# A change to a kernel

A Trainium2 kernel in raw Bass. Each change is traced through the code before it is run; then its result is given, and at the end why.

## The inputs

From the reference program:

~~~python
D_MODEL = 1024
BATCH = 1
SEQ = 2048
DEPTH = 1
N_MIXERS = 4
BLOCK = 128
EPS = 1e-6
SB_HEADS = 16
SB_HEAD_DIM = D_MODEL // SB_HEADS
SB_WIDTH = SB_HEADS * SB_HEAD_DIM
GM_WIDTH = 2 * D_MODEL
GM_CHUNK = 128
GM_GROUPS = 16
CV_WIDTH = 2 * D_MODEL
CV_KERNEL = 31
FX_HEADS = 16
FX_HEAD_DIM = D_MODEL // FX_HEADS
FX_WIDTH = FX_HEADS * FX_HEAD_DIM
kernel_name = "hybrid_sb_gmlp_conv_fox_trunk"
_drawn_inputs = setup_inputs
def setup_inputs(seed: int = 0) -> dict:
    key = jax.random.key(seed)
    ks = iter(jax.random.split(key, 32))
    nA, nB, nC, nD = _layer_counts()
    f32 = jnp.float32
    def nrm(shape, scale):
        return jax.random.normal(next(ks), shape, f32) * scale
    def gain(n, width):
        return 1.0 + nrm((n, width), 0.02)
    d_in = D_MODEL ** -0.5
    return {
        "x": nrm((BATCH, SEQ, D_MODEL), 1.0),
        "a_norm": gain(nA, D_MODEL),
        "a_w_in": nrm((nA, D_MODEL, 4 * SB_WIDTH), d_in),
        "a_w_out": nrm((nA, SB_WIDTH, D_MODEL), SB_WIDTH ** -0.5),
        "b_norm": gain(nB, D_MODEL),
        "b_w_in": nrm((nB, D_MODEL, 3 * GM_WIDTH), d_in),
        "b_v_ln_g": gain(nB, GM_WIDTH),
        "b_v_ln_b": nrm((nB, GM_WIDTH), 0.02),
        "b_w_s": nrm((nB, GM_GROUPS, GM_CHUNK, GM_CHUNK), GM_CHUNK ** -0.5),
        "b_b_s": 1.0 + nrm((nB, GM_GROUPS, GM_CHUNK), 0.1),
        "b_w_out": nrm((nB, GM_WIDTH, D_MODEL), GM_WIDTH ** -0.5),
        "c_norm": gain(nC, D_MODEL),
        "c_w_in": nrm((nC, D_MODEL, 3 * CV_WIDTH), d_in),
        "c_conv_w": nrm((nC, CV_KERNEL, CV_WIDTH), CV_KERNEL ** -0.5),
        "c_conv_b": nrm((nC, CV_WIDTH), 0.02),
        "c_ln_g": gain(nC, CV_WIDTH),
        "c_ln_b": nrm((nC, CV_WIDTH), 0.02),
        "c_w_out": nrm((nC, CV_WIDTH, D_MODEL), CV_WIDTH ** -0.5),
        "d_norm": gain(nD, D_MODEL),
        "d_w_in": nrm((nD, D_MODEL, 4 * FX_WIDTH + FX_HEADS), d_in),
        "d_b_f": 3.0 + nrm((nD, FX_HEADS), 0.5),
        "d_w_out": nrm((nD, FX_WIDTH, D_MODEL), FX_WIDTH ** -0.5),
        "final_norm": 1.0 + nrm((D_MODEL,), 0.02),
    }
def setup_inputs(seed=0):
    import zlib
    import numpy as np
    out = dict(_drawn_inputs(seed))
    spreads = {}
    factors = {'a_norm': 4.658, 'final_norm': 2.825}
    for name, (base, spread) in spreads.items():
        noise = np.random.default_rng([zlib.crc32(name.encode()), seed]).standard_normal(out[name].shape)
        drawn = base * np.exp(spread * noise) if base else spread * noise
        out[name] = __import__('jax').numpy.asarray(drawn.astype(out[name].dtype))
    for name, factor in factors.items():
        out[name] = (out[name] * factor).astype(out[name].dtype)
    return out
~~~

## The kernel

This version passes the check below. Parts that the changes do not touch are left out, as marked.

~~~python
import concourse.bass as bass
from concourse import mybir
from contextlib import ExitStack
F32 = mybir.dt.float32
F32R = mybir.dt.float32r
BF16 = mybir.dt.bfloat16
ALU = mybir.AluOpType
ACT = mybir.ActivationFunctionType
P = 128
S = 2048
D = 1024
H = 16
DH = D // H
KT = D // P
NB = S // P
CH = 512
NC = S // CH
CB = CH // P
EPS = 1e-6
Z_SCALE = DH ** -0.5
HD = D // 2
HH = H // 2
GB = 2
GT = GB * P
SCRATCH = 1024
KB = 1024
AT_IDENT = SCRATCH + 128
AT_HT_HI = AT_IDENT + 512
AT_HT_LO = AT_HT_HI + 64 * KB
BASE = AT_HT_LO + 64 * KB
AT_W = [(BASE + 8 * KB * b, BASE + 8 * KB * b + 4 * KB) for b in range(2)]
AT_Y = BASE + 16 * KB
AT_Q = [BASE + 86 * KB, BASE + 92 * KB]
AT_U = BASE + 32 * KB
AT_RT = BASE + 56 * KB
AT_DV = BASE + 72 * KB
AT_PAIR = BASE + 80 * KB
AT_OST = BASE + 82 * KB
AT_MADE = [BASE + at * KB for at in (84, 85, 91)]
AT_MASK = BASE + 88 * KB
AT_VT = BASE + 90 * KB
AT_SMALL = AT_VT + 512
AT_WV = [(BASE, BASE + 16 * KB), (BASE + 32 * KB, BASE + 48 * KB)]
AT_XT = [BASE + 64 * KB, BASE + 68 * KB, BASE + 72 * KB]
AT_XROW = [BASE + 76 * KB, BASE + 84 * KB]
AT_VST = BASE + 80 * KB
AT_JUNK = BASE + 92 * KB
AT_VFIRST = AT_U + 16 * KB
AT_WSTAGE = [(BASE + a * KB, BASE + b * KB) for a, b in ((16, 24), (20, 28), (84, 76))]
RW = len(AT_WSTAGE)
AT_WO_HI = AT_HT_HI
AT_WO_LO = AT_HT_LO
AT_SLOT = [(AT_HT_HI + 32 * KB, AT_HT_HI + 40 * KB, AT_HT_LO + 32 * KB),
           (AT_HT_HI + 48 * KB, AT_HT_HI + 56 * KB, AT_HT_LO + 48 * KB)]
AT_SLOT += [(BASE + at * KB, BASE + (at + 8) * KB, BASE + (at + 16) * KB) for at in (0, 24, 48)]
AT_XAGAIN = [AT_HT_LO + 40 * KB, AT_HT_LO + 44 * KB, BASE + 72 * KB, BASE + 76 * KB]
AT_NORM_ROW = AT_HT_LO + 56 * KB
AT_JUNK2 = AT_HT_LO + 60 * KB
AT_STAT2 = AT_HT_LO + 62 * KB
def place(nc, name, shape, dt, offset):
    return nc.alloc_sbuf_tensor_at(name, shape, dt, offset=offset)
def as_f32(ap):
    return ap.bitcast(F32)
QPM = 3 * KT
LAST_G = KT - 2
def column_tiles():
    tiles = []
    for i in range(KT):
        tiles += [("k", i), ("q", i)]
        if i >= 2:
            tiles.append(("g", i - 2))
    return tiles + [("g", i) for i in range(LAST_G, KT)]
def projection_groups():
    number = {tile: n for n, tile in enumerate(TILES)}
    order = []
    for i in range(KT):
        k, q = number["k", i], number["q", i]
        if i == 0:
            order += [(k, 0), (q, 0), (k, 1), (k, 2), (k, 3), (q, 1), (q, 2), (q, 3)]
        else:
            order += [(tile, c) for tile in (k, q) for c in range(NC)]
        if i >= 2:
            order += [(number["g", i - 2], c) for c in range(NC)]
    first, last = number["g", LAST_G], number["g", KT - 1]
    order += [(first, 2), (first, 0), (first, 1), (last, 2), (last, 0), (last, 1), (first, 3), (last, 3)]
    return [(t, 2 * c + f) for t, c in order for f in range(2)]
TILES = column_tiles()
GROUPS = projection_groups()
NT = len(TILES)
NG = len(GROUPS)
GROUP_OF = {(TILES[t][0], TILES[t][1], c // 2): g for g, (t, c) in enumerate(GROUPS)}
FIRST_G = [min(g for g, (t, _) in enumerate(GROUPS) if t == n) for n in range(NT)]
FINAL_G = [max(g for g, (t, _) in enumerate(GROUPS) if t == n) for n in range(NT)]
def high_stores(g, parity):
    return sum(16 for n in range(parity, g + 1, 2) if TILES[GROUPS[n][0]][0] != "g")
def low_stores(g, parity):
    return 16 * len(range(parity, g + 1, 2))
def column_tile_index(tile):
    kind, pair = tile
    return {"q": 0, "k": KT, "g": 2 * KT}[kind] + pair
STEPS = [(h, c, j, r) for h in range(H) for c in range(NC) for j in range(c, NC) for r in range(CB)]
HS = len(STEPS) // H
NS = len(STEPS)
PAIR = 2
NU = NS // CB
LEAD = 2
RU, RO = 3, 1
HALF = P // 2
GW = CH // 2
LEAD_SCORES = LEAD * CB
TURN_AFTER = 4
WARM = 9
BEFORE = 10
AHEAD = {-2: (BEFORE, BEFORE + 1), -1: (BEFORE + 2, BEFORE + 3)}
FIRST = BEFORE + 4
BEHIND = 30
SWITCH = 4
def score_cols(m):
    _, c, j, r = STEPS[m]
    return r * P if j == c else 0
def sigma_block(m):
    _, c, j, r = STEPS[m]
    return CB - 1 - r if j == c else r
def turn_width(m):
    _, c, j, _ = STEPS[m]
    return (sigma_block(m) + 1) * P if j == c else CH
def blocks_of_pair(p):
    return (turn_width(PAIR * p) + turn_width(PAIR * p + 1)) // P
STREAM = (NG - FIRST) * QPM
STREAM_HALVES = 2 * (NU - 4)
SCAN_COLUMN, LOW_COLUMN = 5.8, 2.3
def spare_columns(h):
    s, p = h // 2, h
    low = blocks_of_pair(p) * P
    scans = [CH - score_cols(m) for m in range(PAIR * h + LEAD_SCORES - PAIR, PAIR * h + LEAD_SCORES) if m < NS]
    scored = [CH - score_cols(m) for m in range(PAIR * h + LEAD_SCORES, PAIR * h + LEAD_SCORES + PAIR) if m < NS]
    weighed = 2 * blocks_of_pair(max(p - 1, 0)) * P
    return SCAN_COLUMN * sum(scans) + LOW_COLUMN * low - low - weighed - 1.5 * sum(scored)
def limits():
    spare = [spare_columns(h) / (GW + 10) for h in range(STREAM_HALVES)]
    more = (STREAM + BEHIND - sum(spare)) / STREAM_HALVES
    upto, total = [0], 0.0
    for h in range(2 * NU):
        total += spare[h] + more if h < STREAM_HALVES else 0
        upto.append(max(upto[-1], min(round(total), STREAM + BEHIND)))
    return upto
UPTO = limits()
FINISHED = {}
for g in range(FIRST, NG):
    at = (g - FIRST + 1) * QPM + BEHIND
    FINISHED.setdefault(min(h for h in range(2 * NU) if UPTO[h + 1] >= at), []).append(g)
DONE = [-LEAD_SCORES - 1] * BEFORE + [CB * s + CB - 1 for s in sorted(AHEAD) for _ in AHEAD[s]]
DONE += [PAIR * h + 1 for h in sorted(FINISHED) for _ in FINISHED[h]]
LOAD_W = {DONE[FINAL_G[t - 2]] + 1: t for t in range(2, NT)}
LAG = {n: 5 if n < 0 else 9 for n in LOAD_W}
HI_W = {n + LAG[n]: t for n, t in LOAD_W.items()}
PARTS = 4
WO_FROM = [DONE[GROUP_OF["g", KT - 1, c]] + 1 for c in range(2)]
WO_AT = {WO_FROM[k // (KT // 2)] + k % (KT // 2): k for k in range(KT)}
WO_HIGH_AT = {WO_FROM[k // (KT // 2)] + 6 + k // (KT // 2) + 2 * (k % (KT // 2)): k for k in range(KT)}
def each_head(offsets):
    return {max(HS * h + at, -LEAD_SCORES): (h, j) for h in range(H) for j, at in enumerate(offsets) if h or j > 1}
PAIR_LOAD = each_head((-36, -24, -14, -2))
PAIR_DIF = each_head((-32, -20, -12, 0))
PAIR_HI = each_head((-28, -18, -6, 2))
PAIR_LO = each_head((-26, -16, -4, 4))
TG = S // GT
OUTM = GB * 2 * QPM
RG = len(AT_SLOT)
RX = len(AT_XAGAIN)
SHORT_FROM = DONE[GROUP_OF["g", KT - 1, 2]] + 1
LAST_K_FROM = NS - HS + 5 * CB + 1
REST_FROM = DONE[NG - 1] + 1
PIECE = 2
PIECES = KT // PIECE
PIECE_STEP = [SHORT_FROM + 8, SHORT_FROM + 11, SHORT_FROM + 14, LAST_K_FROM + 4] + [REST_FROM + at for at in (6, 7, 8, 10)]
LAST_PIECE_STEP = PIECE_STEP[-1] + 8
SUM_AT = {n: i for i, n in enumerate(PIECE_STEP)}
GATE_AT = {n + 4: i for i, n in enumerate(PIECE_STEP)}
HIGH_AT = {n + 8: i for i, n in enumerate(PIECE_STEP)}
OUT_SLOT = NU - 2
LAST_SLOT = LAST_PIECE_STEP // CB
def chunk_end(u):
    h, c, j, _ = STEPS[CB * u]
    return NC * h + c if j == NC - 1 else None
def blocks_before(m):
    return turn_width(m - 1) // P if m % PAIR else 0
def inside(u):
    return 0 <= u < NU
CHAIN = 5
def rms_chain(nc, dve, chain, count, mean_sq, root, recip, tmp):
    def link(ins):
        nonlocal count
        ins.then_inc(chain, 1)
        count = count + 1
        dve.wait_ge(chain, count)
    link(nc.vector.reciprocal(recip, root))
    link(nc.vector.tensor_tensor(tmp, recip, recip, ALU.mult))
    link(nc.vector.tensor_tensor(tmp, tmp, mean_sq, ALU.mult))
    link(nc.vector.tensor_scalar(tmp, tmp, -0.5, 1.5, ALU.mult, ALU.add))
    link(nc.vector.tensor_tensor(recip, recip, tmp, ALU.mult))
    return count
def all_stages(nc, x, xT, a_norm, w_v, w_qkg, w_out, wo_low_parts, v_dram, qk_hi, qk_lo, g_dram, o_hi, o_lo,
                         final_norm, out):
    with ExitStack() as ctx:
        def sem(name):
            return ctx.enter_context(nc.semaphore(name))
        def sems(name, count):
            return [sem(f"{name}{n}") for n in range(count)]
        ident = place(nc, "ident", [P, P], F32, AT_IDENT)
        hT_hi = place(nc, "hT_hi", [P, NC, KT, CH], F32R, AT_HT_HI)
        hT_lo = place(nc, "hT_lo", [P, NC, KT, CH], F32R, AT_HT_LO)
        wv_hi = [place(nc, f"wv_hi{f}", [P, KT, HD], F32R, AT_WV[f][0]) for f in range(2)]
        wv_lo = [place(nc, f"wv_lo{f}", [P, KT, HD], F32R, AT_WV[f][1]) for f in range(2)]
        wv_raw = [place(nc, f"wv_raw{f}", [P, KT, HD], F32, AT_WV[f][1]) for f in range(2)]
        xt = [place(nc, f"x_T{n}", [P, KT, P], F32, at) for n, at in enumerate(AT_XT)]
        xrow = [place(nc, f"x_rows{n}", [P, D], F32, at) for n, at in enumerate(AT_XROW)]
        vst = [place(nc, f"v_stage{n}", [P, HD], F32, AT_VST + 2 * KB * n) for n in range(2)]
        va = place(nc, "v_here", [P, CB, DH], F32, AT_PAIR)
        vb = place(nc, "v_next", [P, CB, DH], F32, AT_PAIR + KB)
        junk = place(nc, "square_junk", [P, D], BF16, AT_JUNK)
        norm_col = place(nc, "a_norm_col", [P, KT], F32, AT_SMALL)
        stat = place(nc, "stat", [P, NB, 4], F32, AT_SMALL + 32)
        scale = place(nc, "token_scale", [P, NB], F32, AT_SMALL + 32 + 256)
        zeros = place(nc, "zeros", [H, DH], F32, AT_SMALL + 352)
        none = place(nc, "zeros_first", [H, DH], F32, AT_SMALL + 608)
        v_first = place(nc, "v_first_rows", [NB, D], F32, AT_VFIRST)
        w_hi = [place(nc, f"w_hi{b}", [P, KT, P], F32R, AT_W[b][0]) for b in range(2)]
        w_lo = [place(nc, f"w_lo{b}", [P, KT, P], F32R, AT_W[b][1]) for b in range(2)]
        w_raw = [place(nc, f"w_raw{b}", [P, KT, P], F32, AT_W[b][1]) for b in range(2)]
        made = [place(nc, f"made{n}", [P, GW], F32R, at) for n, at in enumerate(AT_MADE)]
        k_hi = place(nc, "k_hi_twice", [P, S], F32R, AT_Y)
        k_lo = place(nc, "k_lo_twice", [P, S], F32R, AT_Y + 8 * KB)
        q_hi = [place(nc, f"q_hi{n}", [P, CH // 2], F32R, at) for n, at in enumerate(AT_Q)]
        q_lo = [place(nc, f"q_lo{n}", [P, CH // 2], F32R, at + KB) for n, at in enumerate(AT_Q)]
        dv_head = place(nc, "dv_head", [P, NB, P], F32R, AT_DV)
        u_t = [[place(nc, f"u{n}_{r}", [P, CH], F32, AT_U + 2 * KB * (CB * n + r)) for r in range(CB)] for n in range(RU)]
        rt_hi = [place(nc, f"r_turned_hi{n}", [P, PAIR * CH], F32R, AT_RT + 8 * KB * n) for n in range(2)]
        rt_lo = [place(nc, f"r_turned_lo{n}", [P, PAIR * CH], F32R, AT_RT + 8 * KB * n + 4 * KB) for n in range(2)]
        o_st = [place(nc, f"o_stage{n}", [P, CH], F32, AT_OST + 2 * KB * n) for n in range(RO)]
        unbroken = place(nc, "unbroken", [P, CH], F32, AT_MASK)
        vT = place(nc, "v_first_T", [P, KT, NB], F32, AT_VT)
        wo_hi = place(nc, "wo_hi", [P, KT, D], F32R, AT_WO_HI)
        wo_raw = place(nc, "wo_raw", [P, KT, D], F32, AT_WO_HI)
        wo_lo = place(nc, "wo_lo", [P, KT, D], F32R, AT_WO_LO)
        stage_raw = [place(nc, f"w_out_raw{n}", [P, D], F32, at[0]) for n, at in enumerate(AT_WSTAGE)]
        stage_lo = [place(nc, f"w_out_lo{n}", [P, D], F32R, at[1]) for n, at in enumerate(AT_WSTAGE)]
        stage_hi = [place(nc, f"w_out_hi{n}", [P, D], F32R, at[1]) for n, at in enumerate(AT_WSTAGE)]
        oa = [place(nc, f"o_part_hi{n}", [P, KT, GT], F32, at[0]) for n, at in enumerate(AT_SLOT)]
        ob = [place(nc, f"o_part_lo{n}", [P, KT, GT], F32, at[1]) for n, at in enumerate(AT_SLOT)]
        gt = [place(nc, f"gate{n}", [P, KT, GT], F32, at[2]) for n, at in enumerate(AT_SLOT)]
        m_hi = [place(nc, f"gated_hi{n}", [P, KT, GT], F32R, at[1]) for n, at in enumerate(AT_SLOT)]
        m_lo = [place(nc, f"gated_lo{n}", [P, KT, GT], F32R, at[2]) for n, at in enumerate(AT_SLOT)]
        xy = [place(nc, f"x_again{n}", [P, D], F32, at) for n, at in enumerate(AT_XAGAIN)]
        norm_row = place(nc, "final_norm_row", [P, D], F32, AT_NORM_ROW)
        junk2 = place(nc, "square_junk2", [P, D], BF16, AT_JUNK2)
        stat2 = place(nc, "stat2", [P, RX, 4], F32, AT_STAT2)
        last_sums = place(nc, "last_block_sums", [P, 4], F32, AT_STAT2 + 128)
        def pb(name):
            return ctx.enter_context(nc.psum_tensor(name, [P, CH], F32))
        z_ps = [pb(f"z_ps{n}") for n in range(3)]
        turn_ps = ctx.enter_context(nc.psum_tensor("turn_ps", [P, 2, CH], F32))
        t_ps = [turn_ps[:, 0, :], turn_ps[:, 1, :], pb("group_ps0"), pb("group_ps1")]
        g_ps = [z_ps[2], t_ps[2], t_ps[3]]
        o_ps = pb("o_ps")
        p_ps = z_ps[1:]
        early_ps = p_ps + t_ps[:2]
        row_ps = [z_ps[0]] + t_ps[:3]
        v_ps = p_ps + [t_ps[3], o_ps]
        y_ps = [p_ps, t_ps[:2], t_ps[2:], [z_ps[0], o_ps]]
        s_ident = sem("ident_ready")
        s_norm = sem("norm_col_loaded")
        s_x = sems("x_loaded", 2)
        s_xT = sems("xT_loaded", 3)
        s_xTq = [sems(f"xT{b}_quarter_loaded", 4) for b in range(2)]
        s_wnormed = sem("w_raw_times_norm")
        s_wvraw = [sems("wv0_raw_loaded", KT), sems("wv1_raw_loaded", 4)]
        s_wvhi = sem("wv_hi_ready")
        s_wvlo = sem("wv_lo_ready")
        s_sumsq = sem("sum_squares_ready")
        s_mean = sem("mean_square_ready")
        s_root = sem("root_ready")
        s_chain = sem("rms_chain")
        s_row = sem("scale_turned")
        s_scaled = sem("xT_scaled")
        s_qhi = sem("first_quarters_hi_ready")
        s_qlo = sem("first_quarters_lo_ready")
        s_xThalf = sem("xT2_first_half_loaded")
        s_halfhi = sem("third_block_first_half_hi_ready")
        s_halflo = sem("third_block_first_half_lo_ready")
        s_hhi = sem("hT_hi_ready")
        s_hlo = sem("hT_lo_ready")
        s_v = sem("v_ready")
        s_vst = sem("v_evacuated")
        s_vout = sems("v_stored", 2)
        s_zero = sem("zero_row_ready")
        s_zrow = sem("zero_row_stored")
        s_va = sem("v_pair_loaded")
        s_dif = sem("dv_ready")
        s_dhi = sem("dv_hi_ready")
        s_dlo = sem("dv_lo_ready")
        s_vfirst = sem("v_first_loaded")
        s_vturned = sem("v_first_turned")
        s_vT = sem("v_first_ready")
        s_wraw = sems("w_raw_loaded", 2)
# ... lines 306 to 361 left out
        LAST = NB - 1
        LAST_PARTS = [slice(0, CH), slice(CH, CH + CH // 2), slice(CH + CH // 2, D)]
        def block_of(s):
            return s // CB, slice((s % CB) * P, (s % CB + 1) * P)
        def piece_ks(i):
            k = i % PIECES * PIECE
            return slice(k, k + PIECE)
        def y_banks(n):
            return y_ps[max(n - 1, 0) % len(y_ps)]
        last_banks = y_banks(LAST) + [y_banks(LAST - 3)[0]]
        def half(f):
            return slice(f * KT // 2, (f + 1) * KT // 2)
        def quarter(q):
            return slice(2 * q, 2 * q + 2)
        def loads_of_xT(n):
            return n // 3 + (1 if n % 3 == 2 else 0)
        def v_stored(eng, v):
            eng.wait_ge(s_vout[v % 2], sum(32 if n % NB else 16 for n in range(v % 2, v + 1, 2)))
        def turned(p):
            return turn_ps[:, :, 0:blocks_of_pair(p) * HALF].rearrange("p half (t n) -> p half t n", n=HALF)
        def by_halves(tile, p):
            return tile[:, 0:blocks_of_pair(p) * P].rearrange("p (t half n) -> p half t n", half=2, n=HALF)
        def made_hi(g):
            return made[2 * g % 3]
        def made_lo(g):
            return made[(2 * g + 1) % 3]
        def highs_stored(eng, g):
            for parity in range(2):
                if high_stores(g, parity):
                    eng.wait_ge(s_ghi[parity], high_stores(g, parity))
        def lows_stored(eng, g):
            for parity in range(2):
                eng.wait_ge(s_gst[parity], low_stores(g, parity))
        def diagonal(u):
            return STEPS[CB * u][1] == STEPS[CB * u][2]
        def score_bank(m):
            return z_ps[m % 2][:, 0:CH - score_cols(m)]
        def bank_of(g):
            if g < BEFORE:
                return early_ps[g % 4]
            if g < FIRST:
                return t_ps[g - BEFORE]
            return g_ps[(g - FIRST) % 3]
        def finished(h):
            return FINISHED.get(h, [])
        def dv_free(eng, h, j):
            if h and j < NC - 1:
                eng.wait_ge(s_dvused, (NC - 1) * (h - 1) + j + 1)
            if h and j == NC - 1:
                eng.wait_ge(s_o, NC * h)
        with nc.Block() as block:
            @block.sync
            def _(sp):
                def load_x(s):
                    if s >= 2:
                        sp.wait_ge(s_sumsq, s - 1)
                    sp.dma_start(xrow[s % 2][:], x[s * P:(s + 1) * P, :]).then_inc(s_x[s % 2], 16)
                def load_xT(n):
                    if n >= 3:
                        sp.wait_ge(s_hlo, n - 2)
                    sp.dma_start(xt[n % 3][:], xT[n % NB]).then_inc(s_xT[n % 3], 16)
                def load_first(b, q):
                    sp.dma_start(xt[b][:, quarter(q), :], xT[b][:, quarter(q), :]).then_inc(s_xTq[b][q], 16)
                def load_wv_first(k):
                    sp.dma_start(wv_raw[0][:, k, :], w_v[0, :, k, :]).then_inc(s_wvraw[0][k], 16)
                def load_wv_second(q):
                    sp.dma_start(wv_raw[1][:, quarter(q), :], w_v[1, :, quarter(q), :]).then_inc(s_wvraw[1][q], 16)
# ... lines 429 to 435 left out
                def load_w(t):
                    if t >= 2:
                        sp.wait_ge(s_p, FINAL_G[t - 2] + 1)
                    sp.dma_start(w_raw[t % 2][:], w_qkg[column_tile_index(TILES[t])]).then_inc(s_wraw[t % 2], 16)
                def load_out_weight(k):
                    if k == 0:
                        sp.wait_ge(s_sumsq, NB)
                    if k >= RW:
                        sp.wait_ge(s_wost[k % RW], 16 * (k // RW))
                    sp.dma_start(stage_raw[k % RW][:], w_out[k * P:(k + 1) * P, :]).then_inc(s_woraw[k % RW], 16)
                def store_out_weight(k):
                    rows = slice(k * P, (k + 1) * P)
                    sp.wait_ge(s_wolo, k + 1)
                    sp.dma_start(wo_low_parts[rows, :], as_f32(stage_lo[k % RW][:])).then_inc(s_wost[k % RW], 16)
                def out_weights_stored(k):
                    for n in range(RW):
                        sp.wait_ge(s_wost[n], 16 * len(range(n, k + 1, RW)))
                def load_k(h, j):
                    highs_stored(sp, GROUP_OF["k", h // 2, j])
# ... lines 455 to 473 left out
                def chunk_stored(c):
                    sp.wait_ge(s_oout[c % RO], 32 * ((NC * (H - 1) + c) // RO + 1))
                def load_group(t, k, loaded):
                    rows, cols = slice(k.start * P, k.stop * P), slice(t * GT, (t + 1) * GT)
                    for tile, src in ((oa, o_hi), (ob, o_lo), (gt, g_dram)):
                        sp.dma_start(tile[t % RG][:, k, :], src[rows, cols].rearrange("(k p) t -> p k t", p=P)).then_inc(loaded, 16)
                def load_xy(b):
                    if b >= RX:
                        sp.wait_ge(s_stored[b % RX], 16 * (b // RX))
                    sp.dma_start(xy[b % RX][:], x[b * P:(b + 1) * P, :]).then_inc(s_xy[b % RX], 16)
# ... lines 484 to 611 left out
                                        pattern=[[-1, P]], channel_multiplier=1).then_inc(s_ident, 1)
                nc.gpsimd.memset(unbroken[:], 1.0).then_inc(s_const, 1)
                pool.wait_ge(s_const, 1)
                nc.gpsimd.affine_select(out=unbroken[:], in_=unbroken[:], compare_op=ALU.is_ge, fill=0.0, base=0,
                                        pattern=[[-1, CH]], channel_multiplier=1).then_inc(s_const, 1)
                def weight_normed(t, ks):
                    if ks.start == 0:
                        pool.wait_ge(s_wraw[t % 2], 16 * (t // 2 + 1))
                    for k in ks:
                        last = nc.gpsimd.tensor_scalar(w_raw[t % 2][:, k, :], w_raw[t % 2][:, k, :], norm_col[:, k:k + 1], None, ALU.mult)
                    if ks.stop == KT:
                        last.then_inc(s_wnormed, 1)
                def weight_lo(t, ks):
                    if ks.start == 0:
                        pool.wait_ge(s_whi, t + 1)
                    for k in ks:
                        last = nc.gpsimd.tensor_tensor(w_lo[t % 2][:, k, :], w_raw[t % 2][:, k, :],
                                                       as_f32(w_hi[t % 2][:, k, :]), ALU.subtract)
                    if ks.stop == KT:
                        last.then_inc(s_wlo, 1)
                def dif(h, j):
                    d = NC * h + j
                    pool.wait_ge(s_va, 32 * (d + 1))
                    nc.gpsimd.tensor_tensor(va[:], vb[:], va[:], ALU.subtract).then_inc(s_dif, 1)
                def dv_low(h, j):
                    d = NC * h + j
                    pool.wait_ge(s_dhi, d + 1)
                    blocks = slice(j * CB, (j + 1) * CB)
                    nc.gpsimd.tensor_tensor(dv_head[:, blocks, DH:P], va[:], as_f32(dv_head[:, blocks, 0:DH]),
                                            ALU.subtract).then_inc(s_dlo, 1)
                pool.wait_ge(s_norm, 16)
                for t in range(2):
                    weight_normed(t, range(KT))
                for t in range(2):
                    weight_lo(t, range(KT))
                for j in range(2):
                    dif(0, j)
                    dv_low(0, j)
                for n in range(-LEAD_SCORES, NS):
                    if n in PAIR_DIF:
                        dif(*PAIR_DIF[n])
                    if n in PAIR_LO:
                        dv_low(*PAIR_LO[n])
                    for p in range(PARTS):
                        ks = range(p * KT // PARTS, (p + 1) * KT // PARTS)
                        if n - 1 - p in LOAD_W:
                            weight_normed(LOAD_W[n - 1 - p], ks)
                        if n - 1 - p in HI_W:
                            weight_lo(HI_W[n - 1 - p], ks)
            @block.tensor
            def _(pe):
                def turn_scale(s):
                    c, tok = block_of(s)
                    pe.wait_ge(s_chain, CHAIN * (s + 1))
                    nc.tensor.transpose(row_ps[c][:, tok], scale[:, s:s + 1].to_broadcast([P, P]), ident[:]).then_inc(s_row, 1)
                def products(v, ks):
                    f, (c, tok) = v // NB, block_of(v % NB)
                    for k in ks:
                        for n, (a, b) in enumerate(((hT_hi, wv_hi[f]), (hT_hi, wv_lo[f]), (hT_lo, wv_hi[f]))):
                            last = nc.tensor.matmul(v_ps[v % len(v_ps)][:], a[:, c, k, tok], b[:, k, :],
                                                    start=(k == 0 and n == 0), stop=(k == KT - 1 and n == 2))
                    return last
                pe.wait_ge(s_ident, 2)
                for _ in range(WARM):
                    nc.tensor.matmul(z_ps[0][:, 0:P], ident[:], ident[:], start=True, stop=True)
                for q in range(KT // 2):
                    for v in range(2):
                        if q == KT // 2 - 1:
                            pe.wait_ge(s_hlo, v + 1)
                        else:
                            pe.wait_ge(s_qlo, 2 * q + v + 1)
                        for k in range(2 * q, 2 * q + 2):
                            if v == 0:
                                pe.wait_ge(s_wvlo, k + 1)
                            last = products(v, [k])
                        if q == KT // 2 - 1:
                            last.then_inc(s_v, 1)
                for v in range(2, 2 * NB):
                    if v == 2:
                        pe.wait_ge(s_halflo, 1)
                    elif v < NB:
                        pe.wait_ge(s_hlo, v + 1)
                    if v == NB:
                        pe.wait_ge(s_wvlo, 2 * KT)
                    if v >= len(v_ps):
                        pe.wait_ge(s_vst, v - len(v_ps) + 1)
                    products(v, range(KT // 2))
                    if TURN_AFTER <= v < NB + TURN_AFTER:
                        turn_scale(v - TURN_AFTER)
                    if v == 2:
                        pe.wait_ge(s_hlo, v + 1)
                    products(v, range(KT // 2, KT)).then_inc(s_v, 1)
                def project(g):
                    t, c = GROUPS[g]
                    cols = slice(c % 2 * GW, (c % 2 + 1) * GW)
                    if g == FIRST_G[t]:
                        pe.wait_ge(s_wlo, t + 1)
                    if t < 2:
                        pe.wait_ge(s_hlo, NB + (c // 2 + 1) * CB)
                    for n in range(QPM):
                        k, (a, b) = n // 3, ((w_hi, hT_hi), (w_hi, hT_lo), (w_lo, hT_hi))[n % 3]
                        last = nc.tensor.matmul(bank_of(g)[:, 0:GW], a[t % 2][:, k, :], b[:, c // 2, k, cols],
                                                start=(n == 0), stop=(n == QPM - 1))
                    last.then_inc(s_p, 1)
                def score(m, n):
                    h, c, j, r = STEPS[m]
                    if n == 0:
                        if m >= 2:
                            pe.wait_ge(s_u, m - 1)
                        if r == 0 and c == 0:
                            pe.wait_ge(s_k[j], 64 * (h + 1))
                        if r == 0 and j == c:
                            pe.wait_ge(s_q[c % 2], 64 * (2 * h + c // 2 + 1))
                    a, b = ((q_hi, k_hi), (q_lo, k_hi), (q_hi, k_lo))[n]
                    tau = slice(r // PAIR * P, (r // PAIR + 1) * P)
                    low = r in (1, 2)
                    rows = slice(low * HALF, (low + 1) * HALF)
                    sig = slice(j * CH + score_cols(m), (j + 1) * CH)
                    last = nc.tensor.matmul(score_bank(m), a[c % 2][rows, tau], b[rows, sig], start=(n == 0), stop=(n == 2))
                    if n == 2:
                        last.then_inc(s_z, 1)
                def score_pair(m):
                    for n in range(3):
                        score(m, n)
                        score(m + 1, n)
                def turns(p):
                    if p:
                        pe.wait_ge(s_lo, p)
                    for m in range(PAIR * p, PAIR * p + PAIR):
                        _, c, j, _ = STEPS[m]
                        r = sigma_block(m)
                        for t in range(turn_width(m) // P):
                            lo = t * P if j == c else 0
                            at = (blocks_before(m) + t) * HALF
                            for half in range(2):
                                rows = slice(half * HALF, (half + 1) * HALF)
                                last = nc.tensor.transpose(turn_ps[:, half, at:at + HALF],
                                                           u_t[m // CB % RU][t][rows, r * P - lo:(r + 1) * P - lo], ident[rows, rows])
                    last.then_inc(s_t, 1)
                made_so_far = [0, 0]
                def group_half(low):
                    i = made_so_far[low]
                    made_so_far[low] += 1
                    g, n = FIRST + i // QPM, i % QPM
                    t, c = GROUPS[g]
                    cols = slice(c % 2 * GW, (c % 2 + 1) * GW)
                    if n == 0 and low:
                        pe.wait_ge(s_gu, g - FIRST + 1)
                    if n == 0 and not low:
                        pe.wait_ge(s_plo, g - 2)
                        if g == FIRST_G[t]:
                            pe.wait_ge(s_wlo, t + 1)
                    rows = slice(low * HALF, (low + 1) * HALF)
                    k, (a, b) = n // 3, ((w_hi, hT_hi), (w_hi, hT_lo), (w_lo, hT_hi))[n % 3]
                    last = nc.tensor.matmul(bank_of(g)[:, 0:GW], a[t % 2][rows, k, :], b[rows, c // 2, k, cols],
                                            start=(n == 0 and not low), stop=(n == QPM - 1 and low == 1))
                    if n == QPM - 1:
                        last.then_inc(s_p if low else s_gu, 1)
                def left(h, low):
                    limit = UPTO[h + 1] - BEHIND if low else UPTO[h + 1]
                    return max(0, min(limit, STREAM) - made_so_far[low])
                def group_pairs(h, most=QPM):
                    for _ in range(min(left(h, 0), left(h, 1), most)):
                        group_half(0)
                        group_half(1)
                    if most == QPM:
                        for low in range(2):
                            for _ in range(left(h, low)):
                                group_half(low)
                def weigh_half(m, low, part):
                    h, c, j, r = STEPS[m]
                    w, p = turn_width(m), m // PAIR
                    begin, end = j == c and r == 0, j == NC - 1 and r == CB - 1
                    if c == 0 and r == 0 and part == 0:
                        pe.wait_ge(s_dlo, NC * h + j + 1)
                    first = begin and not low and part == 0
                    if first and NC * h + c:
                        pe.wait_ge(s_ost, NC * h + c)
                    rows = slice(low * HALF, (low + 1) * HALF)
                    here = slice(blocks_before(m) * P, blocks_before(m) * P + w)
                    turned_part = (rt_hi, rt_lo)[part]
                    last = nc.tensor.matmul(o_ps[:, 0:w], dv_head[rows, j * CB + sigma_block(m), :], turned_part[p % 2][rows, here],
                                            start=first, stop=(end and not low and part == 1))
                    if part == 1 and m % PAIR == 1:
                        if p % 2 == 0 and not low:
                            last.then_inc(s_wu, 1)
                        elif p % 2 and low:
                            last.then_inc(s_wl, 1)
                        elif p % 2 and end:
                            last.then_inc(s_o, 1)
                        elif p % 2 and j == c:
                            last.then_inc(s_dvused, 1)
                def weigh_beside(p, low, m, h):
                    weighed = inside(p // 2)
                    scored = m < NS
                    if weighed:
                        pe.wait_ge(s_lo, p + 1)
                        if p % 2 == 0 and low:
                            pe.wait_ge(s_wu, p // 2 + 1)
                        if p % 2 and not low:
                            pe.wait_ge(s_wl, p // 2 + 1)
                    for i in range(2 * PAIR):
                        if weighed:
                            weigh_half(PAIR * p + i // 2, low, i % 2)
                        if scored and i < 3:
                            score(m, i)
                    width = 2 * (turn_width(PAIR * p) + turn_width(PAIR * p + 1)) if weighed else 0
                    spare = width - (3 * (CH - score_cols(m)) if scored else 0)
                    idle = low if spare < 0 else 1 - low
                    for _ in range(min(abs(spare) // GW, left(h, idle))):
                        group_half(idle)
                def put_out(start, stop):
                    for i in range(start, stop):
                        t, half, m = i // OUTM, i // QPM, i % QPM
                        n, f, k = half // 2, half % 2, m // 3
                        if i == 0:
                            pe.wait_ge(s_woparts, KT)
                            pe.wait_ge(s_wolow, 16 * KT)
                            pe.wait_ge(s_plo, NG)
                            pe.wait_ge(s_u, NS)
                        if half == 0 and m % (3 * PIECE) == 0:
                            pe.wait_ge(s_plow, k // PIECE + 1)
                        if i == OUTM:
                            pe.wait_ge(s_plow, 2 * PIECES)
                        if t >= 2 and i % OUTM == 0:
                            pe.wait_ge(s_mlo, t - 1)
                        if m == 0 and n == 1:
                            pe.wait_ge(s_res, f + 1)
                        if m == 0 and n == len(y_ps):
                            pe.wait_ge(s_ost, H * NC)
                        if m == 0 and n >= len(y_ps) + 1:
                            pe.wait_ge(s_res, 2 * (n - len(y_ps)) + f + 1)
                        a, b = ((m_hi, wo_hi), (m_hi, wo_lo), (m_lo, wo_hi))[m % 3]
                        tok = slice(n % GB * P, (n % GB + 1) * P)
                        last = nc.tensor.matmul(y_banks(n)[f][:], a[t % RG][:, k, tok], b[:, k, f * CH:(f + 1) * CH],
                                                start=(m == 0), stop=(m == QPM - 1))
                        if m == QPM - 1:
                            last.then_inc(s_y, 1)
                for g in range(BEFORE):
                    if g < 2:
                        pe.wait_ge(s_vst, 2 * NB)
                    elif g < 4:
                        pe.wait_ge(s_hlo, 2 * NB)
                    else:
                        pe.wait_ge(s_plo, g - 3)
                    project(g)
                pe.wait_ge(s_vfirst, 16)
                for k in range(KT):
                    last = nc.tensor.transpose(t_ps[3][:, k * NB:(k + 1) * NB], v_first[:, k * P:(k + 1) * P], ident[0:NB, 0:NB])
                last.then_inc(s_vturned, 1)
                for s in range(-LEAD, 0):
                    pe.wait_ge(s_plo, BEFORE)
                    score_pair(CB * (s + LEAD))
                    if s == -1:
                        pe.wait_ge(s_vT, 1)
                    project(AHEAD[s][0])
                    score_pair(CB * (s + LEAD) + PAIR)
                    project(AHEAD[s][1])
                pe.wait_ge(s_plo, FIRST - 2)
                for s in range(NU):
                    ahead = CB * (s + LEAD)
                    pe.wait_ge(s_r, CB * s + CB)
                    turns(2 * s)
                    weigh_beside(2 * s - 1, 1, ahead, 2 * s)
                    group_pairs(2 * s, SWITCH)
                    weigh_beside(2 * s - 1, 0, ahead + 1, 2 * s)
                    group_pairs(2 * s)
                    if s >= OUT_SLOT:
                        put_out((s - OUT_SLOT) * QPM, (s - OUT_SLOT) * QPM + QPM // 2)
                    turns(2 * s + 1)
                    if diagonal(s):
                        group_pairs(2 * s + 1, SWITCH)
                    weigh_beside(2 * s, 0, ahead + 2, 2 * s + 1)
                    group_pairs(2 * s + 1, SWITCH)
                    weigh_beside(2 * s, 1, ahead + 3, 2 * s + 1)
                    group_pairs(2 * s + 1)
                    if s >= OUT_SLOT:
                        put_out((s - OUT_SLOT) * QPM + QPM // 2, (s - OUT_SLOT + 1) * QPM)
                weigh_beside(2 * NU - 1, 1, NS, 2 * NU - 1)
                weigh_beside(2 * NU - 1, 0, NS, 2 * NU - 1)
                put_out((NU - OUT_SLOT) * QPM, TG * OUTM - QPM)
                pe.wait_ge(s_res, 2 * (LAST - 3) + 2)
                for cols, bank in zip(LAST_PARTS[1:], last_banks[1:]):
                    for k in range(KT):
                        for n, (a, b) in enumerate(((m_hi, wo_hi), (m_hi, wo_lo), (m_lo, wo_hi))):
                            last = nc.tensor.matmul(bank[:, 0:cols.stop - cols.start],
                                                    a[(TG - 1) % RG][:, k, (GB - 1) * P:GB * P], b[:, k, cols],
                                                    start=(k == 0 and n == 0), stop=(k == KT - 1 and n == 2))
                    last.then_inc(s_y, 1)
            @block.scalar
            def _(act):
                def square(s):
                    act.wait_ge(s_x[s % 2], 16 * (s // 2 + 1))
                    if s:
                        act.wait_ge(s_sumsq, s)
                    nc.scalar.activation(junk[:], xrow[s % 2][:], ACT.Square, accum_out=stat[:, s, 0:1]).then_inc(s_sumsq, 1)
                def root(s):
                    act.wait_ge(s_mean, s + 1)
                    nc.scalar.activation(stat[:, s, 2:3], stat[:, s, 1:2], ACT.Sqrt).then_inc(s_root, 1)
                def h_hi(n):
                    c, tok = block_of(n % NB)
                    if n < NB:
                        act.wait_ge(s_xT[n % 3], 16 * loads_of_xT(n))
                    else:
                        act.wait_ge(s_scaled, n - NB + 1)
                        act.wait_ge(s_v, n + 1)
                    nc.scalar.activation(hT_hi[:, c, :, tok], xt[n % 3][:], ACT.Copy).then_inc(s_hhi, 1)
                def first_hi(b, q):
                    c, tok = block_of(b)
                    act.wait_ge(s_xTq[b][q], 16)
                    nc.scalar.activation(hT_hi[:, c, quarter(q), tok], xt[b][:, quarter(q), :],
                                         ACT.Copy).then_inc(s_hhi if q == KT // 2 - 1 else s_qhi, 1)
                def third_hi(f):
                    c, tok = block_of(2)
                    act.wait_ge(s_xThalf if f == 0 else s_xT[2], 16)
                    nc.scalar.activation(hT_hi[:, c, half(f), tok], xt[2][:, half(f), :],
                                         ACT.Copy).then_inc(s_halfhi if f == 0 else s_hhi, 1)
                def wv_high(f, k):
                    act.wait_ge(s_wvraw[f][k if f == 0 else k // 2], 16)
                    nc.scalar.activation(wv_hi[f][:, k, :], wv_raw[f][:, k, :], ACT.Copy, scale=norm_col[:, k:k + 1]).then_inc(s_wvhi, 1)
                def empty_v(v):
# ... lines 933 to 936 left out
                    act.wait_ge(s_chain, CHAIN * (t + 1))
                    nc.scalar.activation(vst[v % 2][:], v_ps[v % len(v_ps)][:], ACT.Copy, scale=scale[:, t:t + 1]).then_inc(s_vst, 1)
                    act.wait_ge(s_vst, v + 1)
                    heads = slice(f * HH, (f + 1) * HH)
# ... lines 941 to 944 left out
                def dv_hi(h, j):
                    d = NC * h + j
                    act.wait_ge(s_dif, d + 1)
                    dv_free(act, h, j)
                    nc.scalar.activation(dv_head[:, j * CB:(j + 1) * CB, 0:DH], va[:], ACT.Copy).then_inc(s_dhi, 1)
                def weight_hi(t):
                    act.wait_ge(s_wnormed, t + 1)
                    nc.scalar.activation(w_hi[t % 2][:], w_raw[t % 2][:], ACT.Copy).then_inc(s_whi, 1)
                def made_high(g):
# ... lines 954 to 958 left out
                    if kind == "g":
                        nc.scalar.activation(as_f32(made_hi(g)[:]), bank_of(g)[:, 0:GW], ACT.Sigmoid).then_inc(s_phi, 1)
                    else:
                        nc.scalar.activation(made_hi(g)[:], bank_of(g)[:, 0:GW], ACT.Copy).then_inc(s_phi, 1)
                def made_place(g):
                    t, c = GROUPS[g]
                    kind, pair = TILES[t]
                    row = pair * P + (D if kind == "k" else 0)
                    return kind, slice(row, row + P), slice(c * GW, (c + 1) * GW)
                def store_high(g):
                    kind, rows, cols = made_place(g)
                    if kind != "g":
                        act.wait_ge(s_phi, g + 1)
                        act.dma_start(qk_hi[rows, cols], as_f32(made_hi(g)[:])).then_inc(s_ghi[g % 2], 16)
                def store_low(g):
                    kind, rows, cols = made_place(g)
                    act.wait_ge(s_plo, g + 1)
                    act.dma_start((g_dram if kind == "g" else qk_lo)[rows, cols], as_f32(made_lo(g)[:])).then_inc(s_gst[g % 2], 16)
                def out_weight_hi(k):
                    act.wait_ge(s_woraw[k % RW], 16 * (k // RW + 1))
                    nc.scalar.activation(stage_hi[k % RW][:], stage_raw[k % RW][:], ACT.Copy).then_inc(s_wohi, 1)
                def out_weight_high(k):
                    act.wait_ge(s_woagain[k], 16)
                    nc.scalar.activation(wo_hi[:, k, :], wo_raw[:, k, :], ACT.Copy).then_inc(s_woparts, 1)
                def stick(m):
                    w = CH - score_cols(m)
                    r = m % CB
                    act.wait_ge(s_z, m + 1)
                    nc.scalar.activation(u_t[(m // CB) % RU][r][:, 0:w], score_bank(m),
                                         ACT.Sigmoid, scale=-Z_SCALE).then_inc(s_u, 1)
                def hi(p):
                    act.wait_ge(s_t, p + 1)
                    nc.scalar.activation(by_halves(rt_hi[p % 2][:], p), turned(p), ACT.Copy).then_inc(s_hi, 1)
                def empty(e):
                    act.wait_ge(s_o, e + 1)
                    if e >= RO:
                        act.wait_ge(s_oout[e % RO], 32 * (e // RO))
                    nc.scalar.activation(o_st[e % RO][:], o_ps[:], ACT.Copy).then_inc(s_ost, 1)
                def store_o(e):
                    h, c = e // NC, e % NC
                    rows, cols = slice(h * DH, (h + 1) * DH), slice(c * CH, (c + 1) * CH)
                    act.wait_ge(s_ost, e + 1)
                    act.dma_start(o_hi[rows, cols], o_st[e % RO][0:DH, :]).then_inc(s_oout[e % RO], 16)
                    act.dma_start(o_lo[rows, cols], o_st[e % RO][DH:P, :]).then_inc(s_oout[e % RO], 16)
# ... lines 1003 to 1011 left out
                def piece_high(i):
                    t, k = i // PIECES, piece_ks(i)
                    act.wait_ge(s_pgated, i + 1)
                    nc.scalar.activation(m_hi[t][:, k, :], oa[t][:, k, :], ACT.Copy).then_inc(s_phigh, 1)
                def gated_high(t):
                    act.wait_ge(s_gated, t - 1)
                    nc.scalar.activation(m_hi[t % RG][:], oa[t % RG][:], ACT.Copy).then_inc(s_mhi, 1)
                def y_root(n):
                    act.wait_ge(s_ymean, n + 1)
                    nc.scalar.activation(stat2[:, n % RX, 2:3], stat2[:, n % RX, 1:2], ACT.Sqrt).then_inc(s_yroot, 1)
# ... lines 1022 to 1121 left out
            def _(dve):
                def mean(s):
                    dve.wait_ge(s_sumsq, s + 1)
                    nc.vector.tensor_scalar(stat[:, s, 1:2], stat[:, s, 0:1], 1.0 / D, EPS, ALU.mult, ALU.add).then_inc(s_mean, 1)
                def chain(s):
                    dve.wait_ge(s_root, s + 1)
                    rms_chain(nc, dve, s_chain, CHAIN * s, stat[:, s, 1:2], stat[:, s, 2:3], scale[:, s:s + 1], stat[:, s, 3:4])
# ... lines 1129 to 1135 left out
                def h_lo(n):
                    c, tok = block_of(n % NB)
                    dve.wait_ge(s_hhi, n + 1)
                    nc.vector.tensor_tensor(hT_lo[:, c, :, tok], xt[n % 3][:], as_f32(hT_hi[:, c, :, tok]),
                                            ALU.subtract).then_inc(s_hlo, 1)
                def first_lo(b, q):
                    c, tok = block_of(b)
                    last = q == KT // 2 - 1
                    dve.wait_ge(s_hhi if last else s_qhi, b + 1 if last else 2 * q + b + 1)
                    nc.vector.tensor_tensor(hT_lo[:, c, quarter(q), tok], xt[b][:, quarter(q), :],
                                            as_f32(hT_hi[:, c, quarter(q), tok]), ALU.subtract).then_inc(s_hlo if last else s_qlo, 1)
                def third_lo(f):
                    c, tok = block_of(2)
                    dve.wait_ge(s_halfhi if f == 0 else s_hhi, 1 if f == 0 else 3)
                    nc.vector.tensor_tensor(hT_lo[:, c, half(f), tok], xt[2][:, half(f), :], as_f32(hT_hi[:, c, half(f), tok]),
                                            ALU.subtract).then_inc(s_halflo if f == 0 else s_hlo, 1)
                def wv_low(f, k):
                    dve.wait_ge(s_wvhi, KT * f + k + 1)
                    nc.vector.scalar_tensor_tensor(wv_lo[f][:, k, :], wv_raw[f][:, k, :], norm_col[:, k:k + 1],
                                                   as_f32(wv_hi[f][:, k, :]), ALU.mult, ALU.subtract).then_inc(s_wvlo, 1)
                def out_weight_lo(k):
                    dve.wait_ge(s_wohi, k + 1)
                    nc.vector.tensor_tensor(stage_lo[k % RW][:], stage_raw[k % RW][:], as_f32(stage_hi[k % RW][:]),
                                            ALU.subtract).then_inc(s_wolo, 1)
                def made_low(g):
# ... lines 1161 to 1165 left out
                    if kind == "g":
                        nc.vector.tensor_tensor(as_f32(made_lo(g)[:]), bank_of(g)[:, 0:GW], as_f32(made_hi(g)[:]), ALU.mult).then_inc(s_plo, 1)
                    else:
                        nc.vector.tensor_tensor(made_lo(g)[:], bank_of(g)[:, 0:GW], as_f32(made_hi(g)[:]), ALU.subtract).then_inc(s_plo, 1)
                def scan(m):
                    _, c, j, r = STEPS[m]
                    u = u_t[(m // CB) % RU][r][:, 0:CH - score_cols(m)]
                    start, other, op = 1.0, unbroken[:, 0:CH - score_cols(m)], ALU.max
                    if j != c:
                        other, op = u, ALU.min
                        w = CH - score_cols(m - CB)
                        start = u_t[(m // CB - 1) % RU][r][:, w - 1:w]
# ... lines 1178 to 1180 left out
                def lo(p):
                    dve.wait_ge(s_hi, p + 1)
                    nc.vector.tensor_tensor(by_halves(rt_lo[p % 2][:], p), turned(p),
                                            by_halves(as_f32(rt_hi[p % 2][:]), p), ALU.subtract).then_inc(s_lo, 1)
                def piece_sum(i):
                    t, k = i // PIECES, piece_ks(i)
                    dve.wait_ge(s_in[t], 48)
                    if i == PIECES - 1:
                        dve.wait_ge(s_first, 48)
                    nc.vector.tensor_tensor(oa[t][:, k, :], oa[t][:, k, :], ob[t][:, k, :], ALU.add).then_inc(s_psum, 1)
                def piece_gate(i):
                    t, k = i // PIECES, piece_ks(i)
                    dve.wait_ge(s_pstart, i + 1)
                    nc.vector.tensor_tensor(oa[t][:, k, :], oa[t][:, k, :], gt[t][:, k, :], ALU.mult).then_inc(s_pgated, 1)
                def piece_low(i):
                    t, k = i // PIECES, piece_ks(i)
                    dve.wait_ge(s_phigh, i + 1)
                    nc.vector.tensor_tensor(m_lo[t][:, k, :], oa[t][:, k, :], as_f32(m_hi[t][:, k, :]), ALU.subtract).then_inc(s_plow, 1)
# ... lines 1199 to 1205 left out
                def gated(t):
                    dve.wait_ge(s_start, t - 1)
                    nc.vector.tensor_tensor(oa[t % RG][:], oa[t % RG][:], gt[t % RG][:], ALU.mult).then_inc(s_gated, 1)
                def gated_low(t):
                    dve.wait_ge(s_mhi, t - 1)
                    nc.vector.tensor_tensor(m_lo[t % RG][:], oa[t % RG][:], as_f32(m_hi[t % RG][:]), ALU.subtract).then_inc(s_mlo, 1)
# ... lines 1212 to 1224 left out
                def last_block():
# ... lines 1226 to 1248 left out
                    dve.wait_ge(s_yfactor, 3)
                    dve.wait_ge(s_scaledy, len(LAST_PARTS))
                    for f in range(2):
                        cols = slice(f * CH, (f + 1) * CH)
# ... lines 1253 to 1320 left out
def stick_breaking_layer(nc, x, xT, a_norm, w_v, w_qkg, w_out, final_norm, out):
    def scratch(name, shape, dt):
        return nc.dram_tensor(name, shape, dt, kind="Internal").ap()
# ... lines 1324 to 1331 left out
def kernel(**inputs):
# ... lines 1333 to 1349 left out
    args = [nc.dram_tensor(name, a.shape, mybir.dt.from_np(a.dtype), kind="ExternalInput").ap() for name, a in arrays.items()]
    out = nc.dram_tensor("out", (S, D), F32, kind="ExternalOutput").ap()
# ... lines 1352 to 1355 left out
~~~

## The check

Each version is built for the chip and then run in the instruction-level simulator with its race detector on. The run must end, and the outputs must be finite and agree with the reference within bounds. A version can fail by a data race, a semaphore race, a deadlock, NaN or inf, wrong values, a read of memory that it has not written, or a refusal by the build. The simulator fills memory that was never written with NaN and refuses most reads of bytes that still belong to an earlier tile.

## Change 1, to the kernel above

~~~diff
--- before.py
+++ after.py
@@ -128,6 +128,7 @@
     return (turn_width(PAIR * p) + turn_width(PAIR * p + 1)) // P
 STREAM = (NG - FIRST) * QPM
 STREAM_HALVES = 2 * (NU - 4)
+MOST = 16
 SCAN_COLUMN, LOW_COLUMN = 5.8, 2.3
 def spare_columns(h):
     s, p = h // 2, h
@@ -137,12 +138,13 @@
     weighed = 2 * blocks_of_pair(max(p - 1, 0)) * P
     return SCAN_COLUMN * sum(scans) + LOW_COLUMN * low - low - weighed - 1.5 * sum(scored)
 def limits():
-    spare = [spare_columns(h) / (GW + 10) for h in range(STREAM_HALVES)]
+    each = [spare_columns(h) / (GW + 10) for h in range(STREAM_HALVES)]
+    spare = [sum(each[max(h - 1, 0):h + 2]) / len(each[max(h - 1, 0):h + 2]) for h in range(STREAM_HALVES)]
     more = (STREAM + BEHIND - sum(spare)) / STREAM_HALVES
     upto, total = [0], 0.0
     for h in range(2 * NU):
         total += spare[h] + more if h < STREAM_HALVES else 0
-        upto.append(max(upto[-1], min(round(total), STREAM + BEHIND)))
+        upto.append(max(upto[-1], min(round(total), STREAM + BEHIND, upto[-1] + MOST)))
     return upto
 UPTO = limits()
 FINISHED = {}
@@ -769,6 +771,8 @@
                         last.then_inc(s_p if low else s_gu, 1)
                 def left(h, low):
                     limit = UPTO[h + 1] - BEHIND if low else UPTO[h + 1]
+                    if low and made_so_far[0] < STREAM:
+                        limit = min(limit, made_so_far[0] - QPM - 2)
                     return max(0, min(limit, STREAM) - made_so_far[low])
                 def group_pairs(h, most=QPM):
                     for _ in range(min(left(h, 0), left(h, 1), most)):
~~~

### Trace

1. Hunks in order.
 - `MOST = 16` is a new module constant.
 - `limits()` averages `spare` over up to three neighbouring halves and caps each step of `upto` at 16. That moves `UPTO`, `FINISHED`, `DONE`, `LOAD_W`, `HI_W`, `PIECE_STEP` and `LAST_SLOT`.
 - `left()` holds the low half of the streamed projection to `made_so_far[0] - QPM - 2` until the high half is complete. It touches the order of `group_half` matmuls on banks `g_ps`, with `s_gu`, `s_p`, `s_plo`.

2. Sizes. There are 24 tiles with 8 groups each, so `NG` = 192. `STREAM` = 178·24 = 4272. `NS` = 640, `NU` = 160, `STREAM_HALVES` = 312. The mean is 4302/312 = 13.8 per half, under the cap of 16.

3. Does the capped list still reach 4302? If not, the `min(...)` for `FINISHED` is empty and construction stops. A full half has spare near 13.9, and `more` is near 2.0. Old increments in a middle head run about 20, 14, 21, 16, 17, 17, 2, ... with a peak near 21. The averaged ones run about 15.8, 18.1, 16.8, 17.7, 16.4, 11.7, 11.5, ... The cap leaves a lag of about 5 after half 4 of a head, and halves 5 and 6 absorb it. At the end, halves 309 to 311 want about 16.8, 17.3, 19.1, so `UPTO[312]` is near 4297. The loop runs over `2 * NU` = 320 halves and `total` stays at 4302, so half 312 supplies the rest. Every `at` is found.

4. Consequence: group 191 finishes in half 312, so `DONE[191]` = 625 and `REST_FROM` = 626. The last pieces sum at 632, 633, 634, 636, and `LAST_PIECE_STEP` = 644, giving `LAST_SLOT` = 161. Does TensorE need this earlier? `put_out(0, ...)` begins in slot 158 after `group_pairs(316)`, past half 312, and waits `s_plo` for `NG`. Slots 158 and 159 issue i = 0 to 47, which ask `s_plow` only for 1 to 4. Piece 3 stays at `LAST_K_FROM + 4` = 625, with its high at 633. The wait for 8 is at `i == OUTM` = 96, after the slot loop. The ACT and DVE loops that consume `LAST_SLOT` are left out; the constant is derived, not fixed.

5. Can low matmuls start a group before its high half ends? Low waits `s_gu, g - FIRST + 1` on the same queue, so this would hang. With low count at most made0 − 26, the next low index is at most made0 − 27, while starting relative group i needs made0 ≥ 24(i+1). The new line supplies that. In `group_pairs`, both counters advance together and the high goes first. In `weigh_beside` the count is fixed before the loop, and only one counter moves, so the bound holds.

6. Does the new bound leave low work undone where `FINISHED` promises it? Full `group_pairs(h)` first takes high to `UPTO[h+1]`, then recomputes `left(h, 1)`: min(U − 30, U − 26) = U − 30. When U exceeds 4272, high equals `STREAM` and the bound is off. Thus the group finishes in the promised half.

7. Can high wait for an evacuation that sits behind it? `group_half(0)` waits `s_plo, g - 2`, which means group g−3 was drained. Starting index 24(i+3) needs `UPTO[h+1]` ≥ 24(i+3)+1. Low at the end of half h−1 is `UPTO[h]` − 30 ≥ `UPTO[h+1]` − 46 ≥ 24(i+1)+3. Group g−3 is therefore complete a half earlier. The old peaks gave a wider gap, so this tightens. It also keeps high and low of different groups in different banks modulo 3, so differing row tiles of different groups do not access one bank at the same time, which the Trainium skill's PSUM page calls a collision.

8. Dictionary collisions after the shift? `DONE` in the stream is 2h+1, so both `WO_FROM` values are even. Groups 185 and 187 lie 48 counts apart, at least 3 halves or 6 steps, so `WO_AT` keys (four each) stay distinct. `WO_HIGH_AT` uses even offsets for the first part and odd for the second. At most one group finishes per half, since 16 < 24.

9. Weight timing for the tight tile 23: group 175 finishes at 3918, and group 182's high starts at 4032, 114 later, at least seven halves. `weight_hi` sits at step 2h+11 and needs only earlier PE halves. GpSimd's `weight_lo` waits `s_whi`. No cycle appears.

10. Deadlines for heads: pair 1's q ends at 462, near half 32 in both versions, before head 2's scores at half 36. `load_q` and `load_k` bodies are partly left out; `highs_stored` guards the printed line of `load_k`.

11. Forecast: no fault found. The riskiest place is the last group's slip to half 312, closed by the wait positions in `put_out`; the low bound closes its own risk. Residual doubt rests on left-out loops using `LAST_SLOT`. A pass is expected.

Verdict before the run: it passes the check (chance of passing: 82 in 100).

### Result

The version passed the check. It also gave the right result on a Trainium2 chip.

## Why change 1 passed

A near version deadlocked:

~~~text
DeadlockException: Deadlock detected!
simulate(): machine quiescent with 22 timeline(s) still parked — deadlock:
  core 0 I-1874: parked on SemWait { wait: SyncWait { sync_type: semaphore, id: 151, ant_name: Some("dv_hi_ready"), wait_mode: sem_ge_imm, wait_value: Some(4), wait_reg: None }, receive_overhead_ns: 35 }
  core 0 I-25340: parked on SemWait { wait: SyncWait { sync_type: semaphore, id: 170, ant_name: Some("scores_ready"), wait_mode: sem_ge_imm, wait_value: Some(11), wait_reg: None }, receive_overhead_ns: 8 }
[cut]
~~~

From that version to this one:

~~~diff
--- before.py
+++ after.py
@@ -772,4 +772,6 @@
                 def left(h, low):
                     limit = UPTO[h + 1] - BEHIND if low else UPTO[h + 1]
+                    if low and made_so_far[0] < STREAM:
+                        limit = min(limit, made_so_far[0] - QPM - 2)
                     return max(0, min(limit, STREAM) - made_so_far[low])
                 def group_pairs(h, most=QPM):
~~~

The place most easily broken is the order of the two halves of a streamed group. A low half opens with `pe.wait_ge(s_gu, g - FIRST + 1)`, and `s_gu` rises only at the last of 24 high matmuls on the same queue.

Recounted from `limits()`, `UPTO[1]` is 15 and `UPTO[2]` is 31 (15 + `MOST`). Without the bound, `group_pairs(1, SWITCH)` has `left(1, 1)` = 31 − 30 = 1. It issues the 16th high matmul, then the first low matmul, which waits for a 24th high matmul queued behind it. TensorE stops.

The message fits: `scores_ready` at 11 means scores 0 to 9 finished and score 10 did not. Score 10 comes in `weigh_beside(0, 0, 10, 1)`, just after that call. `dv_hi_ready` is likely a consequence; the printed part names no TensorE wait, but up to this call both versions issue the same TensorE instructions, and the code leaves this wait unsatisfiable.

The new line gives 15 − 24 − 2 = −11, so no low matmul issues there. While the high half is incomplete, low index 24i needs `made_so_far[0]` ≥ 24i + 27, above the 24i + 24 required. The deciding rule comes from the code: a queue cannot wait for its own later instruction.

The earlier passing kernel lacked the bound, but its unsmoothed numbers give `UPTO[2]` = 30, so that call issued no low matmul.

The trace in hindsight. The forecast was right. Step 5 decided it: "this would hang" and "The new line supplies that" are what the near version's run shows. Recounted: `STREAM` = 4272, the increments of step 3 (16.7, 17.2 and 19.0, where it says about 16.8, 17.3 and 19.1), `DONE[191]` = 625, and 3918 against 4032 in step 9. Step 11 ranked the last group's slip to half 312 as riskiest; the near version stopped in slot 0, at the low bound. Step 5 proved the bound sufficient without running half 1, where its absence bites at once. Steps 4 and 10 noted loops left out; the pass settles those doubts for this version.

To carry over. When a quota table that paces two interleaved streams on one queue is reshaped, check at its first entries that a stream waiting on the other's semaphore cannot be issued before the instruction that increments it; a fixed lag such as `BEHIND` does not ensure that once one step exceeds its margin.
